# A change to a kernel

A Trainium2 kernel in raw Bass. Each change is traced through the code before it is run; then its result is given, and at the end why.

## The inputs

From the reference program:

~~~python
D_MODEL = 1024
BATCH = 1
SEQ = 256
DEPTH = 1
HEAD_DIM = 64
ATTN_GROUPS = ((128, 1), (512, 4), (2048, 16))
N_GROUPS = len(ATTN_GROUPS)
ATTN_HEADS_PER_GROUP = 4
ATTN_GROUP_WIDTH = ATTN_HEADS_PER_GROUP * HEAD_DIM
Q_BLOCK = 128
ROPE_THETA = 10000.0
RWKV_HEADS = 8
RWKV_WIDTH = RWKV_HEADS * HEAD_DIM
DECAY_LORA = 32
ICLR_LORA = 32
GATE_LORA = 96
RWKV_GN_EPS = 64e-5
D_FF = 4 * D_MODEL
PLE_DIM = 256
NORM_EPS = 1e-6
ATTN_QKV_COLS = 3 * N_GROUPS * ATTN_GROUP_WIDTH
RWKV_SPLITS = (RWKV_WIDTH, 2 * RWKV_WIDTH, 3 * RWKV_WIDTH,
               3 * RWKV_WIDTH + DECAY_LORA, 3 * RWKV_WIDTH + DECAY_LORA + ICLR_LORA)
RWKV_COLS = 3 * RWKV_WIDTH + DECAY_LORA + ICLR_LORA + GATE_LORA
GATE_COLS = 2 * D_MODEL
IN_COLS = ATTN_QKV_COLS + RWKV_COLS + GATE_COLS
SB_HEADS = 4
DSA_HEADS = 4
NSA_HEADS = 4
BRANCH_WIDTH = 4 * HEAD_DIM
IDX_HEADS = 4
IDX_DIM = 64
DSA_TOPK = 256
CMP_LEN = 32
CMP_STRIDE = 16
CMP_HIDDEN = 128
SEL_LEN = 64
SEL_TOPN = 16
WINDOW = 512
def setup_inputs(seed=0):
    out = dict(first_inputs(seed))
    for name, value in second_inputs(seed + 1).items():
        if name != "x":
            out[name + "_2"] = value
    return out
def setup_inputs(seed=0):
    import zlib
    import numpy as np
    out = dict(_drawn_inputs(seed))
    spreads = {}
    factors = {'rwkv_k_k': 6.16,
     'rwkv_k_a': 3.393,
     'rwkv_ln_w': 3.925,
     'rwkv_ln_b': 4.059,
     'mix_post_norm': 3.843,
     'ffn_pre_norm': 4.05,
     'ffn_post_norm': 4.598,
     'ple_post_norm': 4.829,
     'norm_mix_2': 3.307,
     'cmp_pos_k_2': 8.0,
     'cmp_w1_k_2': 3.588,
     'cmp_w2_k_2': 3.198,
     'cmp_pos_v_2': 6.583,
     'norm_mem_q_2': 8.0,
     'norm_mem_kv_2': 8.0,
     'norm_ffn_2': 2.813}
    for name, (base, spread) in spreads.items():
        noise = np.random.default_rng([zlib.crc32(name.encode()), seed]).standard_normal(out[name].shape)
        drawn = base * np.exp(spread * noise) if base else spread * noise
        out[name] = __import__('jax').numpy.asarray(drawn.astype(out[name].dtype))
    for name, factor in factors.items():
        out[name] = (out[name] * factor).astype(out[name].dtype)
    return out
~~~

## The kernel

This version passes the check below. Parts that the changes do not touch are left out, as marked.

~~~python
from contextlib import ExitStack
import itertools
import math
import numpy as np
import concourse.bass as bass
from concourse import mybir
F32 = mybir.dt.float32
F32R = mybir.dt.float32r
ALU = mybir.AluOpType
ACT = mybir.ActivationFunctionType
AX = mybir.AxisListType.X
NEG = -1e30
# ... lines 13 to 95 left out
    def up(self, *name, by=1):
        self.n += by
        assert self.value.setdefault(name, self.n) == self.n, (self.handle, name)
        return self.handle
# ... lines 100 to 113 left out
    def then_inc(self, sem, by=1):
        return self
# ... lines 116 to 122 left out
class Turns:
# ... lines 124 to 155 left out
    def alternate(self, a, b, order):
        more = {"a": True, "b": True}
        while any(more.values()):
            for x in order:
                if more[x]:
                    more[x] = self.go(x, a if x == "a" else b)
                    if more[x]:
                        yield
    def paired(self, a, b):
        more = True
        while self.go("a", a):
            if more:
                more = self.go("b", b)
            yield
        while more:
            more = self.go("b", b)
            if more:
                yield
# ... lines 174 to 204 left out
def program(nc, A, consts, vecs, pt, out):
    with ExitStack() as ctx:
# ... lines 207 to 217 left out
        P = OPE + 2048
# ... lines 219 to 232 left out
        def view(off, n):
            for x, a, b in ((low, 0, P), (mid_, P, P + 11776), (high, P + 11776, P + 31264)):
                if a <= off and off + n <= b:
                    return x[:, off - a:off - a + n]
            assert False, (off, n)
        def view3(off, a, b):
            return view(off, a * b).rearrange("p (a b) -> p a b", a=a)
# ... lines 240 to 255 left out
        def half_of(x, i, n):
            return x[:, i, 512 * n:512 * n + 512]
# ... lines 258 to 265 left out
        sm_at = [(small(2), small(1), small(1)) for _ in range(2)]
# ... lines 267 to 272 left out
        lo = view(P + 2048, 1024)
        pE = view3(OPE, 2, 1024)
        R = P + 11776
        zm = view3(R, 14, 256)
# ... lines 277 to 280 left out
        o_attn = view3(P + 30720, 2, 256)
        o_rwkv = view3(P + 13824, 4, 256)
        E4, CS, CSC, Q4, Qi, Qx, A4, KK, KM = [view(o, 1024) for o in (oE, oCS, oCSC, oQ, oQi, oQx, oA, oKK, oKM)]
        G4, BON, TMP, onez = view(oG, 1024), view(oBON, 1024), view(oBK, 1024), view(oVT, 1024)
        AR = view(oAR, 2048).rearrange("p (c i w t) -> p c i w t", c=4, i=2, w=2)
        VT = view3(oVT, 2, 512)
        BK = view3(oBK, 2, 512)
        zr, zk = zm[:, 0:4, :], zm[:, 4:8, :]
        zk_f, zv_f = view(R + 1024, 1024), view(R + 2048, 1024)
        H0_f = view(R + 3072, 512)
        H0 = H0_f.rearrange("p (c w v) -> p c w v", c=4, w=2)
        LS, L21, XA, XB, TL, UA = [view(P + o, 512) for o in (15360, 15872, 17408, 17920, 18432, 19968)]
# ... lines 293 to 299 stand in the diff
        qk = view3(P + 4096, 12, 256)
        vtok = view3(P + 7168, 2, 768)
        rz1 = [view3(P + 8704 + 1024 * i, 2, 256) for i in range(2)]
        rt1 = [view3(P + 9216 + 1024 * i, 2, 256) for i in range(2)]
        gates_sb = view3(P, 2, 2048)
        at_sm = [view(P + 8704 + 1536 * par, 768) for par in range(2)]
        at_eT = [view(P + 8704 + 1536 * par + 768, 768) for par in range(2)]
        mt = view3(P + 11776, 2, 1024)
        tm = [view(P + 8704 + 512 * i, 512) for i in range(4)]
        mHi, mLo = rview3(P + 25600, 8, 256), rview3(P + 27648, 8, 256)
        H = view3(P + 7168, 2, 1024)
        XN = view3(P + 9216, 2, 1024)
# ... lines 312 to 314 left out
        gain = {"ff": view(P, 1024), "pg": view(P + 1024, 1024), "in2": view(P + 2048, 1024), "fi": view(P + 28672, 1024)}
# ... lines 316 to 331 left out
        Z, SPL, TM = view(P + 26152, 1536), view(P + 27688, 1536), view(P + 29224, 1536)
# ... lines 333 to 335 left out
        for i, (o_rel, o_acc, o_e, o_et) in enumerate(((P + 11264, P + 30760, P + 25128, P + 25640),
                                                       (P + 1536, P + 2560, P + 3392, P + 4416))):
            W = 128 * (i + 1)
            dsa_mem.append((view3(o_rel, 4, W), view(o_acc, W), view(o_acc + W, W), view3(o_e, 4, W), view(o_et, 4 * W)))
        nsa_mem = []
        for i, (o_e, o_et, o_ec, o_etc) in enumerate(((P + 23080, P + 23592, P + 24616, P + 24104),
                                                      (P + 9216, P + 10240, P + 6468, P + 6528))):
            W = 128 * (i + 1)
            nsa_mem.append((view3(o_e, 4, W), view(o_et, 4 * W), view(o_ec, 60).rearrange("p (h n) -> p h n", h=4), view(o_etc, 512)))
        blk = view(P + 4928, 1024).rearrange("p (l n) -> p l n", l=32)
        w1_sb = view3(P + 13824, 32, 128)
        cw2 = view(P + 3072, 256)
        hd = view3(P + 3904, 2, 128)
        hT, hx, hy = [view(P + 5952 + 32 * n, 32) for n in range(3)]
        kc, vc = view(P + 6324, 16), view(P + 6340, 128)
# ... lines 351 to 357 left out
        mem_eT = [view(P + 12800 + 2048 * i, 1024) for i in range(2)]
        hid2 = view3(P + 11776, 22, 256)
        sl = [view(P + 2048 + 256 * i, 256) for i in range(2)]
        def slot_at(n):
            return OPE if n == 6 else OR + 2048 * n
        def slot(n):
            return view(slot_at(n), 2048)
# ... lines 365 to 409 left out
        ST = {"st1": Stream("st1", w_in, slots_1, [s for _, s in slots_1], rview3(OR + 2048 * 3, 8, 256), ulr,
                            [rview(OR + 2048 * 4, 2048), rview(OR + 2048 * 1, 2048)]),
              "st2": Stream("st2", w2in, slots_2, [s for _, s in slots_2], rview3(OR + 2048 * 2, 8, 256), ulr,
                            [rview(OR + 2048 * 4, 2048), rview(OR + 2048 * 1, 2048)]),
              "ff": Stream("ff", None, slots_f, [s for _, s in slots_f], None, None,
                           [rview(P + 24064, 2048), rview(P + 26112, 2048)], rview(P + 19968, 4096)),
              "fn": Stream("fn", None, slots_n, [s for _, s in slots_n], None, None,
                           [rview(P + 21504, 2048), rview(P + 23552, 2048)], rview(P + 17408, 4096))}
        HEAD = {"z": (2, plan_z), "ff": (3, plan_f), "in2": (3, plan_2), "fn": (2, plan_n)}
        DOWN = {"dn1": (A["w_ff_out"][0], hid1, 32, P + 3072, P + 19968), "dn2": (A["w_ffn_out_2"][0], hid2, 22, P + 3072, P + 17408)}
        WO = {"wo1": (A["w_out"][0], [P + 15360 + 2048 * n for n in range(4)], mHi, mLo),
# ... lines 421 to 427 stand in the diff
            count(n) for n in ("id_in", "vec_in", "const_in", "lora_in", "pt_in", "xr_in", "mem_in", "cw2_in", "out_done")]
        w1_in = count("w1_in")
        gain_in = {k: count("gain_" + k) for k in ("ff", "pg", "in2", "fi")}
        slot_in = [count(f"slot_in{n}") for n in range(7)]
        ple_pe, ple_act = count("ple_pe"), count("ple_act")
        seam_pe, seam_act, seam_dve, seam_pool = [count("seam_" + n) for n in ("pe", "act", "dve", "pool")]
        head_pe = count("head_pe")
        z_act, z_dve, z_pool = count("z_act"), count("z_dve"), count("z_pool")
        split_act, split_dve = count("split_act"), count("split_dve")
        main_pe, main_act, main_dve, main_pool = [count("main_" + n) for n in ("pe", "act", "dve", "pool")]
        rope_pe, rope_act, rope_dve, rope_pool = [count("rope_" + n) for n in ("pe", "act", "dve", "pool")]
        rw_pe, rw_act, rw_dve, rw_pool = [count("rwkv_" + n) for n in ("pe", "act", "dve", "pool")]
        at_pe, at_act, at_dve = [count("attn_" + n) for n in ("pe", "act", "dve")]
        up_pe, up_dve = count("up_pe"), count("up_dve")
# ... lines 442 to 457 left out
        def sync_program(e):
# ... lines 459 to 494 left out
            for k in range(2):
                load(("rwkv_up", k), (0, 2)[k], [cols(A["w_rwkv_up"][0], 0, 1024, 2 * k, 2, 0, 1024)], up_pe.at("r", 1, 1))
# ... lines 497 to 501 left out
            q.wait_ge(*up_dve.at("m", 1, 1))
# ... lines 503 to 531 left out
            q.wait_ge(*up_dve.at(1, 1, 1))
# ... lines 533 to 550 left out
            e.dma_start(o_d[:, 1, 512:1024], half_of(XN, 1, 1)).then_inc(out_done.land(1, 1), 16)
            q.wait_ge(*out_done.at(1, 0))
        def tensor_program(e, turns):
            q = Waits(e)
            free = {b: () for b in range(8)}
            pa, pg = itertools.cycle((2, 3, 4)), itertools.cycle((0, 1))
# ... lines 557 to 800 left out
            def gates():
                for r in (2, 3, 0, 1):
                    yield from gate(r, (lambda: rotate("qk", 5, 2, rz1[1])) if r == 2 else nothing)
            rw_bank = itertools.cycle((4, 5, 6, 7))
            def rwkv():
# ... lines 806 to 877 left out
                def normed(i):
# ... lines 879 to 883 left out
                    for c in range(4):
                        t = tr(o[:, 128 * c:128 * c + 128], YC[:, 128 * c:128 * c + 128])
# ... lines 886 to 889 left out
                for i in range(2):
# ... lines 891 to 935 left out
                    def chain():
# ... lines 937 to 998 left out
                    if i == 0:
                        yield from first()
                        yield from turned()
                        yield from chain()
                    else:
                        yield from turns.paired(itertools.chain(first(), chain()), normed(0))
# ... lines 1005 to 1047 left out
                    if i == 0:
                        b = next(rw_bank)
                        o = bank(b)
                        q.wait_ge(*rw_act.at("bk", 1))
                        for h in range(8):
                            c, p, s = h // 2, h % 2, slice(64 * h, 64 * h + 64)
                            oo = o[64 * p:64 * p + 64, 64 * c:64 * c + 64]
                            mm(oo, BK[:, 0, s], U[:, s], True, False)
                            t = mm(oo, BK[:, 1, s], VT[:, 0, s], False, True)
                        t.then_inc(rw_pe.up("h"), 1)
                        free[b] = [rw_dve.at("h", 1)]
                    yield
# ... lines 1060 to 1065 stand in the diff
                        nb = 3 * (i + 1)
                        bs = [next(pa) for _ in range(i + 2)]
                        for b in bs:
                            bank(b)
                        q.wait_ge(*rope_dve.at("qk", 5, "sum"))
                        def score(par, g, b, o):
                            half = half_rows[par]
                            return mm(PSUM[:, bs[b], o:o + W], qk[half, 2 * g + hh, 128 * i:128 * i + 128], qk[half, 6 + 2 * g + hh, 0:W], True, True)
                        if i == 0:
                            for g in range(3):
                                for par in range(2):
                                    t = score(par, g, par, 128 * g)
# ... lines 1078 to 1094 left out
                        for par in range(2):
                            q.wait_ge(*at_dve.at("e", i, hh, par))
                            for b0 in range(0, nb, 4):
# ... lines 1098 to 1100 left out
                                for j in range(k):
                                    t = tr(p[:, 128 * j:128 * j + 128], at_sm[par][:, 128 * (b0 + j):128 * (b0 + j) + 128])
# ... lines 1103 to 1119 left out
            def up(tag, key, K, l, wait, freed, ring=pg):
                for i in range(2):
                    for n in range(2):
                        b = next(ring)
                        p = bank(b)
                        wait(i)
                        for k in range(K):
                            q.wait_ge(*landed(*key(k // 2)))
                            t = mm(p, l[:, k, 128 * i:128 * i + 128],
                                   slot(held(*key(k // 2)))[:, 1024 * (k % 2) + 512 * n:1024 * (k % 2) + 512 * n + 512], k == 0, k == K - 1)
                        t.then_inc(up_pe.up(tag, i, n), 1)
                        free[b] = freed(i, n)
                        yield
            def wait_attention(i):
                q.wait_ge(*at_act.at("o", 1, 1))
            def wait_rwkv(i):
                q.wait_ge(*rw_dve.at("o", i))
# ... lines 1137 to 1144 stand in the diff
            turns.alone(ups)
            turns.alone(turn_parts("wo1", 0, mt, up_dve.at("m", 0, 1)))
            first_rows = block("wo1", 0, (0, 2))
            for _ in range(3):
                turns.go("wo", first_rows)
            turns.beside(first_rows, turn_parts("wo1", 1, mt, up_dve.at("m", 1, 1)), 1)
            turns.beside(block("wo1", 1, (1, 3)), seam("ff", 0), 9)
            def ff_in(tag):
                yield from head(tag, (0, 1, 2), lambda n: [main_dve.at(tag, n)], nothing)
                n = HEAD[tag][0]
                for j in range(len(ST[tag].slots)):
                    if ST[tag].wide(j):
# ... lines 1157 to 1180 left out
            pa2 = itertools.cycle((2, 3, 4))
            def up2(b, ring):
# ... lines 1183 to 1185 left out
                return up(b, lambda k: ("up2", b), 2, oC[:, 2 * b:2 * b + 2, :], wait,
                          lambda i, n: [up_dve.at(b, i, n) if b == 0 else up_dve.at(b, i, n, "read")], ring)
            ups = [up2(0, pg), up2(1, pg), up2(2, itertools.cycle((1, 3, 4)))]
# ... lines 1189 to 1372 left out
            turns.alone(turn_parts("wo2", 0, mt2, up_dve.at(2, 0, 1)))
            def fill():
                yield from turn_parts("wo2", 1, mt2, up_dve.at(2, 1, 1))
# ... lines 1376 to 1409 left out
            pm = [itertools.cycle((2, 3, 4)), itertools.cycle((5, 6, 7))]
# ... lines 1411 to 1475 left out
        def scalar_program(e, turns):
            q = Waits(e)
            pa, pg = itertools.cycle((2, 3, 4)), itertools.cycle((0, 1))
# ... lines 1479 to 1488 left out
            def post_square(tag, i, y):
                for n in range(2):
                    act(half_of(XN, i, n), y[n], ACT.Square, accum=norm_ss[tag, i][:, n:n + 1]).then_inc(seam_act.up(tag, i, "ps", n), 1)
# ... lines 1492 to 1530 left out
            def feature_chunk(st, j, widths, read):
                steps = 1 + len(widths)
                for n in range(steps):
# ... lines 1534 to 1574 left out
            e.dma_start(view(OV, 128), vecs).then_inc(vec_in.land("vec"), 16)
# ... lines 1576 to 1622 left out
            def gate(r):
                def read(i, p):
                    act(gates_sb[:, i, 512 * r:512 * r + 512], p, ACT.Tanh, scale=0.5).then_inc(main_act.up("g1", r, i), 1)
                yield from token_range(st1, GATE_AT[r], 2, read)
            def gates():
                for r in (2, 3, 0, 1):
                    yield from gate(r)
            rw_bank = itertools.cycle((4, 5, 6, 7))
            def rwkv():
# ... lines 1632 to 1683 left out
                def normed(i, p):
# ... lines 1685 to 1688 left out
                    copy(Y, p).then_inc(rw_act.up("y", i), 1)
                    yield
                    q.wait_ge(*rw_dve.at("yd", i))
                    act(YC, Y, ACT.Square).then_inc(rw_act.up("yq", i), 1)
# ... lines 1693 to 1702 left out
                for i in range(2):
# ... lines 1704 to 1707 left out
                    def chain():
                        for lv in range(6):
                            next(rw_bank), next(rw_bank)
                            yield
                            oA, oB = bank(next(rw_bank)), bank(next(rw_bank))
                            q.wait_ge(*rw_pe.at("X", i, lv, 0))
                            if lv < 5:
                                copy(XA, oA).then_inc(rw_act.up("x", i, lv, 0), 1)
                                q.wait_ge(*rw_pe.at("X", i, lv, 1))
                                copy(XB, oB).then_inc(rw_act.up("x", i, lv, 1), 1)
                            else:
                                upper, lower = half_rows
                                q.wait_ge(*rw_pe.at("X", i, lv, 1))
                                copy(XB[lower], oB[lower]).then_inc(rw_act.up("x", i, lv, 1), 1)
                                copy(XA[lower], oA[lower]).then_inc(rw_act.up("xa", i), 1)
                                copy(UA[upper], oA[upper]).then_inc(rw_act.up("x", i, lv, 0), 1)
                            yield
                        next(rw_bank)
                        yield
                        o = bank(next(rw_bank))
                        q.wait_ge(*rw_pe.at("X21", i))
                        copy(XB[half_rows[0]], o[half_rows[0]]).then_inc(rw_act.up("x21", i), 1)
                        yield
                    if i == 0:
                        yield from first()
                        yield from turned()
                        yield from chain()
                    else:
                        yield from turns.paired(itertools.chain(first(), chain()), normed(0, y0))
                    next(rw_bank)
                    yield
                    next(rw_bank)
                    yield
                    p = bank(next(rw_bank))
                    if i == 0:
                        y0 = p
                        next(rw_bank)
                    yield
# ... lines 1746 to 1751 stand in the diff
                        for _ in range(i + 2):
                            next(pa)
                        for par in range(2):
                            q.wait_ge(*at_dve.at("r", i, hh, par, i))
# ... lines 1756 to 1762 stand in the diff
                                p = bank(next(pa))
                                q.wait_ge(*at_pe.at("t", i, hh, par, b0))
                                copy(at_eT[par][:, 128 * b0:128 * (b0 + k)], p[:, 0:128 * k]).then_inc(at_act.up("t", i, hh, par, b0), 1)
                            yield
                        yield
                        p = bank(next(pa))
                        q.wait_ge(*at_pe.at("o", i, hh))
                        copy(o_attn[:, hh, 128 * i:128 * i + 128], p[:, 0:128]).then_inc(at_act.up("o", i, hh), 1)
                        yield
            def up_steps():
                for _ in range(4):
                    yield
            ups = up_steps()
            over = [rw_dve.at("o", 1), rw_pe.at("yt", 1)]
            def rwkv_up():
                for n in range(4):
                    next(rw_bank)
                    if n >= 2:
                        split_wo("wo1", n - 2, *over)
# ... lines 1782 to 1789 stand in the diff
            turns.alone(ups)
            turns.alone(turn_parts("wo1", 0))
            for n in (2, 3):
                split_wo("wo1", n, *over)
            def block():
                for _ in range(8 + 3):
                    yield
            def seam(tag, i, events, y, x_at=None):
                for event in events:
                    q.wait_ge(*event)
                if y is not None:
# ... lines 1801 to 1857 left out
            def seam_ple(i, banks):
# ... lines 1859 to 1861 left out
                for n in range(2):
                    act(half_of(XN, i, n), bank(banks[n]), ACT.Sigmoid).then_inc(seam_act.up("in2", i, "sg", n), 1)
                for n in range(2):
                    q.wait_ge(*seam_dve.at("in2", i, "pe", n))
                    act(half_of(XN, i, n), half_of(pE, i, n), ACT.Square, accum=norm_ss["in2", i][:, n:n + 1]) \
# ... lines 1867 to 1892 left out
            pa2 = itertools.cycle((2, 3, 4))
            ups = [up_steps() for _ in range(3)]
            def gates_main():
                for r in range(6):
                    def read(i, p):
                        if r >= 2:
                            q.wait_ge(*cmp_pe.at("w1", 3, 1))
                        act(half_of(gate2[r // 2], i, r % 2), p, ACT.Tanh, scale=0.5).then_inc(main_act.up("g2", r, i), 1)
# ... lines 1901 to 1932 left out
            def softmax4(done_a, done_d, name, E, nm, den):
                for h in range(4):
                    q.wait_ge(*done_d.at(name[0], h))
                    act(E[:, h, :], E[:, h, :], ACT.Exp, scale=-1.0, bias=nm[:, h:h + 1], accum=den[:, h:h + 1]) \
# ... lines 1937 to 1942 left out
            def dsa(i):
                W = 128 * (i + 1)
                rel, acc, add, E, eT = dsa_mem[i]
                nm, den, rden, m8 = sm_dsa[i]
# ... lines 1947 to 1954 left out
                softmax4(dsa_act[i], dsa_dve[i], ("s", "x"), E, nm, den)
# ... lines 1956 to 1968 left out
            def nsa(i):
                W = 128 * (i + 1)
                E, eT, EC, eTc = nsa_mem[i]
                nm, den, rden, mx = sm_nsa[i]
# ... lines 1973 to 1980 left out
                for br in (1, 2):
                    next(pa2), next(pa2)
                    softmax4(nsa_act[i], nsa_dve[i], (("s", br), ("x", br)), E, nm, den)
# ... lines 1984 to 2027 left out
            pm = [itertools.cycle((2, 3, 4)), itertools.cycle((5, 6, 7))]
            def mem_side(i):
                nm, den, rden = sm_mem[i]
                E, eT = mem_E[i], mem_eT[i]
                next(pm[i]), next(pm[i])
                for h in range(4):
                    q.wait_ge(*mem_dve.at("s", i, h))
                    act(E[:, h, :], E[:, h, :], ACT.Exp, scale=-1.0, bias=nm[:, h:h + 1], accum=den[:, h:h + 1]) \
# ... lines 2036 to 2060 left out
            for n in range(2):
                q.wait_ge(*seam_dve.at("fi", 1, "add", n))
                act(rh[n], halves(half_of(H, 1, n)), ACT.Square, accum=norm_ss["fi", 1][:, n:n + 1]).then_inc(seam_act.up("fi", 1, "sq", n), 1)
            q.wait_ge(*seam_dve.at("fi", 1, "hg", 0))
            q.wait_ge(*seam_pool.at("fi", 1, "nr"))
            act(half_of(XN, 1, 0), half_of(XN, 1, 0), ACT.Identity, scale=norm_ss["fi", 1][:, 4:5]).then_inc(seam_act.up("fi", 1, "y"), 1)
            q.wait_ge(*seam_act.at("fi", 1, "y"))
            e.dma_start(o_d[:, 1, 0:512], half_of(XN, 1, 0)).then_inc(out_done.land(1, 0), 16)
        def vector_program(e, turns):
            q = Waits(e)
            pa, pg = itertools.cycle((2, 3, 4)), itertools.cycle((0, 1))
# ... lines 2072 to 2076 left out
            def stt(o, a, s, b, op0, op1):
                return e.scalar_tensor_tensor(out=o, in0=a, scalar=s, in1=b, op0=op0, op1=op1)
            def norm(tag, i, src, dst):
                ss, rs = norm_ss[tag, i][:, 3:4], norm_ss[tag, i][:, 4:5]
                q.wait_ge(*seam_act.at(tag, i, "ns"))
                ts(rs, ss, 1.0 / 1024, EPS, ALU.mult, ALU.add).then_inc(seam_dve.up(tag, i, "nm"), 1)
                q.wait_ge(*seam_pool.at(tag, i, "nr"))
                ts(dst, src, rs, None, ALU.mult, None).then_inc(seam_dve.up(tag, i, "xn"), 1)
            def post_norm(tag, i, y, h, hsrc):
# ... lines 2086 to 2092 left out
                for n in range(2):
                    c = slice(512 * n, 512 * n + 512)
                    stt(XN[:, i, c], y[n], rs, gain[tag][:, c], ALU.mult, ALU.mult).then_inc(seam_dve.up(tag, i, "pt", n), 1)
# ... lines 2096 to 2104 left out
            def turn_parts(tag, i):
                a = slice(128 * i, 128 * i + 128)
                for b in range(2):
                    n = 5 + (2 * i + b) % 3
                    q.wait_ge(*wo_act.at(tag, "th", i, b))
                    stt(WO[tag][3][:, 4 * b:4 * b + 4, a], quarters(bank(n)), 1.0 if tag == "pg" else 0.5,
# ... lines 2111 to 2191 left out
            def z_read(s):
                pieces = [(64, 0, 1), (96, 1, 1)] if s == 0 else [(128, 0, 2)]
                for n, (p, j, m) in enumerate(pieces):
                    q.wait_ge(*z_act.at(s, n))
                    for h in range(m):
                        c = 2 * order_z[s] + j + h
                        stt(zm[0:p, c, :], ZS[s % 2][0:p, j + h, 0:256], vec("rwkv_mu", c, 1, p), ZT[s % 2][0:p, j + h, :],
# ... lines 2199 to 2224 left out
            def gates():
                for r in (2, 3, 0, 1):
                    yield from gate(r, (lambda: rotate1(5)) if r == 2 else nothing)
            rw_bank = itertools.cycle((4, 5, 6, 7))
            def rwkv():
# ... lines 2230 to 2272 left out
                for c in range(4):
                    s = slice(256 * c, 256 * c + 256)
                    q.wait_ge(*z_dve.at(c))
                    stt(E4[:, s], zm[:, c, :], vec("rwkv_r_k", c), KM[:, s], ALU.mult, ALU.mult).then_inc(rw_dve.up("rk", c), 1)
# ... lines 2277 to 2291 left out
                for c in range(4):
                    stt(AR[:, c, :, 0, :], v42(KK)[:, c], -1.0, v42(Qx)[:, c], ALU.mult, ALU.mult).then_inc(rw_dve.up("ar", c), 1)
# ... lines 2294 to 2314 left out
                def normed(i):
                    mean, var = gn[i]
                    q.wait_ge(*rw_act.at("y", i))
                    e.tensor_reduce(mean, h8(Y), AX, ALU.add).then_inc(rw_dve.up("m1", i), 1)
# ... lines 2319 to 2321 left out
                    tt(h8(Y), h8(Y), bc(mean, 64), ALU.subtract).then_inc(rw_dve.up("yd", i), 1)
# ... lines 2323 to 2325 left out
                    e.tensor_reduce(var, h8(YC), AX, ALU.add).then_inc(rw_dve.up("v1", i), 1)
# ... lines 2327 to 2331 left out
                    tt(h8(YC), h8(Y), bc(var, 64), ALU.mult).then_inc(rw_dve.up("yc", i), 1)
# ... lines 2333 to 2341 left out
                for i in range(2):
# ... lines 2343 to 2363 left out
                    def chain():
                        for lv in range(6):
                            msk = const(C_LV + 128 * (lv - 1) if lv else C_M0, 128)
                            for g in range(2):
                                o = bank(next(rw_bank))
                                r = half_rows[g]
                                q.wait_ge(*rw_pe.at("T", i, lv, g))
                                tt(h8(TL[r]), h8(o[r]), rep(msk[r, r], 8), ALU.mult).then_inc(rw_dve.up("T", i, lv, g), 1)
                            yield
                            next(rw_bank), next(rw_bank)
                            yield
                        o = bank(next(rw_bank))
                        q.wait_ge(*rw_pe.at("S", i))
                        e.tensor_copy(TL[half_rows[1]], o[half_rows[1]]).then_inc(rw_dve.up("S", i), 1)
                        yield
                        next(rw_bank)
                        yield
                    if i == 0:
                        yield from first()
                        yield from turned()
                        yield from chain()
                    else:
                        yield from turns.paired(itertools.chain(first(), chain()), normed(0))
# ... lines 2387 to 2390 left out
                    o = bank(next(rw_bank))
                    q.wait_ge(*rw_pe.at("u", i))
                    e.tensor_copy(U, o).then_inc(rw_dve.up("u", i), 1)
                    yield
                    next(rw_bank)
                    if i == 0:
                        hb = bank(next(rw_bank))[:, 0:256].rearrange("p (c v) -> p c v", c=4)
                        q.wait_ge(*rw_pe.at("h"))
                        q.wait_ge(*rw_act.at("f"))
                        q.wait_ge(*rw_pool.at("h0"))
                        for p in range(2):
                            g = half_rows[p]
# ... lines 2403 to 2414 stand in the diff
                        bs = [bank(next(pa)) for _ in range(i + 2)]
                        for par in range(2):
                            sm = at_sm[par]
                            nm, den, rden = sm_at[par]
                            q.wait_ge(*at_pe.at("s", i, hh, par))
                            if i == 0:
                                pieces = [(bs[par][:, 0:384].rearrange("p (g t) -> p g t", g=3),
                                           ma.rearrange("p (g w t) -> p g w t", g=3, w=2)[:, :, 1, :],
                                           sm[:, 0:384].rearrange("p (g t) -> p g t", g=3))]
                            elif par == 0:
                                pieces = [(bs[0], ma[:, 0:512], sm[:, 0:512]), (bs[1][:, 0:256], ma[:, 512:768], sm[:, 512:768])]
                            else:
                                pieces = [(bs[1][:, 256:512], ma[:, 0:256], sm[:, 0:256]), (bs[2], ma[:, 256:768], sm[:, 256:768])]
                            for n, (ps, mask, dst) in enumerate(pieces):
                                if n:
                                    q.wait_ge(*at_dve.at("r", i, hh, par, n - 1))
# ... lines 2431 to 2441 stand in the diff
                            yield
                        yield
                        next(pa)
                        yield
            def up(tag, events, read, ring=pg):
                for i in range(2):
                    for n in range(2):
                        p = bank(next(ring))
                        q.wait_ge(*up_pe.at(tag, i, n))
                        for event in events:
# ... lines 2452 to 2470 stand in the diff
            turns.alone(ups)
            turns.alone(turn_parts("wo1", 0))
            for n in (2, 3):
                split_wo("wo1", n)
            def block():
                for _ in range(8 + 3):
                    yield
            def seam(tag, i, banks):
                q.wait_ge(*xr_in.at("xr"))
                post_norm(tag, i, [bank(b) for b in banks], H, xr)
                norm(tag, i, H[:, i, :], XN[:, i, :])
# ... lines 2482 to 2496 left out
            def relu2_wide(n, b):
                sums("ff", n, b)
                q.wait_ge(*main_dve.at("ff", n, "x"))
                stt(hid1[:, 2 * n:2 * n + 2, :], rl[n % 2], 0.0, rl[n % 2], ALU.max, ALU.mult).then_inc(main_dve.up("ff", n), 1)
# ... lines 2501 to 2544 left out
            def seam_ple(i):
                q.wait_ge(*ple_act.at(1, 1))
                for n in range(2):
                    q.wait_ge(*seam_act.at("in2", i, "sg", n))
                    tt(half_of(pE, i, n), half_of(pE, i, n), half_of(XN, i, n), ALU.mult).then_inc(seam_dve.up("in2", i, "pe", n), 1)
                post_norm("in2", i, [half_of(pE, i, 0), half_of(pE, i, 1)], H, H)
# ... lines 2551 to 2578 left out
            pa2 = itertools.cycle((2, 3, 4))
            def read_up2(b):
                def read(i, n, p):
                    m, g = half_of(mt2, i, n), half_of(gate2[b], i, n)
                    stt(g, g, 1.0, p, ALU.add, ALU.mult).then_inc(up_dve.up(b, i, n, *(["read"] if b else [])), 1)
                    if b:
                        q.wait_ge(*up_dve.at(b, i, n, "read"))
                        q.wait_ge(*up_dve.at(b - 1, i, n))
                        tt(m, m, g, ALU.add).then_inc(up_dve.up(b, i, n), 1)
                return read
            ups = [up(b, [main_act.at("g2", 2 * b + 1, 1)], read_up2(b), pg if b < 2 else itertools.cycle((1, 3, 4))) for b in range(3)]
# ... lines 2590 to 2597 left out
            def stick():
                st = const(C_ST, 384)
                p0, p1 = [bank(next(pa2)) for _ in range(2)], bank(next(pa2))
                for par in range(2):
                    q.wait_ge(*stick_pe.at("s", par))
                    stt(z4[:, par::2, 0:256], halves(p0[par]), 0.125, rep(st[:, 0:256], 2), ALU.mult, ALU.add) \
                        .then_inc(stick_dve.up("z", par, 0), 1)
                q.wait_ge(*stick_pe.at("s", 2))
                for par in range(2):
                    stt(z4[:, par::2, 256:384], halves(p1)[:, par, :].rearrange("p (h t) -> p h t", h=2), 0.125, rep(st[:, 256:384], 2),
# ... lines 2608 to 2611 left out
                stt(SPL, Z, 0.0, TM, ALU.max, ALU.add).then_inc(stick_dve.up("sp"), 1)
# ... lines 2613 to 2627 left out
            def softmax4(done_a, done_d, done_p, name, E, banks, W, mask, nm, den, rden, gate):
                for h in range(4):
                    q.wait_ge(*done_p.at(name[0], h % 2))
                    o = 256 * (h // 2)
                    e.tensor_tensor_reduce(E[:, h, :], banks[h % 2][:, o:o + W], mask, -0.125, 3e38, ALU.add, ALU.min, nm[:, h:h + 1]) \
                        .then_inc(done_d.up(name[0], h), 1)
                q.wait_ge(*done_a.at(name[1], 3))
                e.reciprocal(rden, den).then_inc(done_d.up(name[2], "r"), 1)
                q.wait_ge(*done_d.at(name[2], "r"))
                if gate is not None:
                    tt(rden, rden, gate, ALU.mult).then_inc(done_d.up(name[2], "g"), 1)
                    q.wait_ge(*done_d.at(name[2], "g"))
                tt(E, E, bc(rden, W), ALU.mult).then_inc(done_d.up(name[2]), 1)
# ... lines 2641 to 2644 left out
            def dsa(i):
                W = 128 * (i + 1)
                rel, acc, add, E, eT = dsa_mem[i]
                nm, den, rden, m8 = sm_dsa[i]
# ... lines 2649 to 2656 left out
                for h in range(4):
                    if h:
                        q.wait_ge(*done.at("acc", h - 1))
                    stt(acc[:, 0:W], rel[:, h, 0:W], wsc[:, 4 * i + h:4 * i + h + 1], src, ALU.mult, ALU.add).then_inc(done.up("acc", h), 1)
# ... lines 2661 to 2677 left out
                softmax4(dsa_act[i], done, dsa_pe[i], ("s", "x", "e"), E, banks, W, add[:, 0:W], nm, den, rden, None)
# ... lines 2679 to 2686 left out
            def nsa_keys():
# ... lines 2688 to 2704 left out
                stt(hT, hy, 1.0, hT, ALU.add, ALU.mult).then_inc(cmp_dve.up("h"), 1)
# ... lines 2706 to 2710 left out
            def nsa(i):
                W = 128 * (i + 1)
                E, eT, EC, eTc = nsa_mem[i]
                nm, den, rden, mx = sm_nsa[i]
# ... lines 2715 to 2717 left out
                for par in range(2):
                    p = bank(next(pa2))
                    q.wait_ge(*nsa_pe[i].at("c", par))
                    stt(EC[:, par::2, :], p[:, 0:32].rearrange("p (h n) -> p h n", h=2)[:, :, 0:15], 0.125,
# ... lines 2722 to 2742 left out
                for br in (1, 2):
# ... lines 2744 to 2746 left out
                    softmax4(nsa_act[i], done, nsa_pe[i], (("s", br), ("x", br), ("e", br)), E, banks, W, msk, nm, den, rden, gi[:, :, br])
# ... lines 2748 to 2773 left out
            def seam_add(tag, i, event, banks, name):
                q.wait_ge(*event)
                for n in range(2):
                    tt(half_of(H, i, n), half_of(H, i, n), bank(banks[n]), ALU.add).then_inc(seam_dve.up(tag, i, "add", n), 1)
# ... lines 2778 to 2795 left out
            pm = [itertools.cycle((2, 3, 4)), itertools.cycle((5, 6, 7))]
            def mem_side(i):
                nm, den, rden = sm_mem[i]
# ... lines 2799 to 2801 left out
                for h in range(4):
                    q.wait_ge(*mem_pe.at("s", i, h % 2))
                    o = 256 * (h // 2)
                    e.tensor_tensor_reduce(E[:, h, :], banks[h % 2][:, o:o + 256], zero, -0.125, 3e38, ALU.add, ALU.min, nm[:, h:h + 1]) \
                        .then_inc(mem_dve.up("s", i, h), 1)
                q.wait_ge(*mem_act.at("x", i, 3))
                e.reciprocal(rden, den).then_inc(mem_dve.up("r", i), 1)
                q.wait_ge(*mem_dve.at("r", i))
                tt(E, E, bc(rden, 256), ALU.mult).then_inc(mem_dve.up("e", i), 1)
# ... lines 2811 to 2828 left out
            def final(i, banks):
                ss, rs = norm_ss["fi", i][:, 3:4], norm_ss["fi", i][:, 4:5]
                q.wait_ge(*down_pe.at("dn2", i, 21))
                for n in range(2):
                    tt(half_of(H, i, n), half_of(H, i, n), bank(banks[n]), ALU.add).then_inc(seam_dve.up("fi", i, "add", n), 1)
                q.wait_ge(*seam_act.at("fi", i, "ns"))
                ts(rs, ss, 1.0 / 1024, EPS, ALU.mult, ALU.add).then_inc(seam_dve.up("fi", i, "nm"), 1)
                q.wait_ge(*seam_pool.at("fi", i, "nr"))
                q.wait_ge(*gain_in["fi"].at("gain"))
                stt(XN[:, i, :], H[:, i, :], rs, gain["fi"], ALU.mult, ALU.mult).then_inc(seam_dve.up("fi", i, "y"), 1)
            def last_half(n, b):
                tt(half_of(H, 1, n), half_of(H, 1, n), bank(b), ALU.add).then_inc(seam_dve.up("fi", 1, "add", n), 1)
                q.wait_ge(*seam_dve.at("fi", 1, "add", n))
                tt(half_of(XN, 1, n), half_of(H, 1, n), gain["fi"][:, 512 * n:512 * n + 512], ALU.mult).then_inc(seam_dve.up("fi", 1, "hg", n), 1)
# ... lines 2843 to 2853 left out
            stt(ss[:, 4:5], ss[:, 1:2], 1.0 / 1024, ss[:, 2:3], ALU.mult, ALU.add).then_inc(seam_dve.up("fi", 1, "nm"), 1)
            q.wait_ge(*seam_dve.at("fi", 1, "hg", 1))
            q.wait_ge(*seam_pool.at("fi", 1, "nr"))
            ts(half_of(XN, 1, 1), half_of(XN, 1, 1), ss[:, 4:5], None, ALU.mult, None).then_inc(seam_dve.up("fi", 1, "y"), 1)
        def gpsimd_program(e, turns):
# ... lines 2859 to 2896 left out
            def steps(n):
                for _ in range(n):
                    yield
# ... lines 2900 to 2903 left out
            for i in range(2):
                root("x", i, "nr", "nm", 4)
# ... lines 2906 to 2908 left out
            turns.alone(steps(2))
            st1 = ST["st1"]
            turns.beside(head("z", st1, nothing, nothing), steps(2), 1)
# ... lines 2912 to 2922 left out
            def gates():
                for r in (2, 3, 0, 1):
                    yield from gate(r, nothing)
            def rwkv():
# ... lines 2927 to 2930 left out
                yield from steps(6)
# ... lines 2932 to 2938 left out
                yield from steps(13)
                def normed(i):
                    yield from steps(2)
                    var = gn[i][1]
                    q.wait_ge(*rw_dve.at("v2", i))
                    tt(var, var, mh.broadcast_to([128, 8]), ALU.pow).then_inc(rw_pool.up("v", i), 1)
                    yield
                    yield from steps(4)
                for i in range(2):
                    if i == 0:
                        q.wait_ge(*rw_pool.at("h0"))
                        q.wait_ge(*rw_dve.at("kt"))
                        e.memset(UA[half_rows[1]], 0.0).then_inc(rw_pool.up("ua"), 1)
                        yield from steps(4 + 2 + 14)
                    else:
                        yield from turns.paired(steps(4 + 14), normed(0))
                    yield from steps(3)
# ... lines 2956 to 2967 stand in the diff
            turns.alone(ups)
            turns.alone(steps(2))
            def seam(tag, i, post, more=3):
                if post:
                    root(tag, i, "pr", "pm", 2)
                root(tag, i, "nr", "nm", 4)
                yield from steps(3)
            first_rows = steps(11)
            for _ in range(3):
                turns.go("wo", first_rows)
            turns.beside(first_rows, steps(2), 1)
            turns.beside(steps(11), seam("ff", 0, True), 9)
# ... lines 2980 to 2984 left out
            def seam_gate(i):
                root("pg", i, "pr", "pm", 2)
                yield from steps(3)
            turns.beside(ff_in("ff"), seam("ff", 1, True), 4)
            turns.beside(steps(4), seam_gate(0), 3)
            turns.beside(steps(11), seam_gate(1), 8)
            turns.beside(steps(11), seam("in2", 0, True), 10)
# ... lines 2992 to 3005 left out
            ups = [steps(4) for _ in range(3)]
# ... lines 3007 to 3011 left out
            def nsa_keys():
# ... lines 3013 to 3020 left out
                yield from steps(3)
                yield steps(8), steps(8)
            turns.drive(gates_main(), nsa_keys(), steps(8), steps(8), steps(8))
# ... lines 3024 to 3026 left out
            turns.alone(steps(2))
            def fill():
                yield from steps(2)
                for i in range(2):
                    root("mk", i, "nr", "nm", 4)
                yield
            def two_norms():
                rows = seam("mq", 0, False)
                next(rows)
                yield from steps(7)
                yield from rows
            first_rows = steps(11)
# ... lines 3039 to 3041 left out
            turns.beside(steps(11), two_norms(), 3)
            turns.beside(steps(4), seam("mq", 1, False), 5)
            turns.alone(steps(4))
            sides = [steps(3), steps(3)]
# ... lines 3046 to 3048 left out
            turns.alone(steps(2))
            turns.beside(steps(2), seam("fn", 0, False), 99)
            turns.beside(ff_in("fn"), seam("fn", 1, False), 2)
            root("fi", 0, "nr", "nm", 4)
            turns.alone(steps(4))
            root("fi", 1, "nr", "nm", 4)
# ... lines 3055 to 3062 left out
        for f, turns in zip((gpsimd_program, scalar_program, tensor_program, vector_program), logs):
            f(Blank(), turns)
        for turns in logs:
# ... lines 3066 to 3112 left out
~~~

## The check

Each version is built for the chip and then run in the instruction-level simulator with its race detector on. The run must end, and the outputs must be finite and agree with the reference within bounds. A version can fail by a data race, a semaphore race, a deadlock, NaN or inf, wrong values, a read of memory that it has not written, or a refusal by the build. The simulator fills memory that was never written with NaN and refuses most reads of bytes that still belong to an earlier tile.

## Change 1, to the kernel above

~~~diff
--- before.py
+++ after.py
@@ -293,7 +293,7 @@
         LR = view(P + 18944, 1024)
         MN = [view(P + 16384, 1024), view(R, 1024)]
         RHS, U = view(oKK, 512), view(oKK + 512, 512)
-        Y, YC = view(R + 1024, 512), view(R + 1536, 512)
+        Y, YC = view(P + 20480, 512), view(P + 20992, 512)
         LS4, L214 = [x.rearrange("p (c w t) -> p c w t", c=4, w=2) for x in (LS, L21)]
         LR4 = LR.rearrange("p (c w t) -> p c w t", c=4, w=2)
         MN4 = [x.rearrange("p (c w t) -> p c w t", c=4, w=2) for x in MN]
@@ -421,7 +421,7 @@
               "pg": (A["w_ple_gate"][0], [P + 11776, P + 13824, P + 15872, P + 3072], gh, gl),
               "wo2": (A["w_out_2"][0], [P + 26152, P + 28200, P + 19968, P + 17920], m2Hi, m2Lo)}
         def order_1():
-            return itertools.chain("msmsm" * 12, "msmsmsm" * 16, "mmsmmsmsmsmsms", itertools.cycle("ms"))
+            return itertools.chain("msmsm" * 12, "msmsmsm" * 5, "ms" * 35, "mssss", itertools.cycle("ms"))
         ple_in = [count("ple_in0"), count("ple_in1")]
         x_in = [count("x_in0"), count("x_in1")]
         id_in, vec_in, const_in, lora_in, pt_in, xr_in, mem_in, cw2_in, out_done = [
@@ -1060,6 +1060,7 @@
                 yield from normed(1)
                 yield from up("r", lambda k: ("rwkv_up", k), 4, o_rwkv, wait_rwkv, lambda i, n: [up_dve.at("r", i, n)], rw_bank)
             def attention():
+                yield
                 for i in range(2):
                     for hh in range(2):
                         W = 128 * (i + 1)
@@ -1137,8 +1138,8 @@
             ups = up("a", lambda k: ("attn_up",), 2, o_attn, wait_attention, lambda i, n: [up_dve.at("a", i, n)])
             def fills():
                 yield from qkv()
-                yield from turns.alternate(gates(), attention(), "aab")
-                for _ in range(2):
+                yield from turns.paired(gates(), attention())
+                for _ in range(4):
                     turns.go("up", ups)
                     yield
             turns.mix(fills(), rwkv(), order_1())
@@ -1746,6 +1747,7 @@
                 yield from normed(1, p)
                 yield from rwkv_up()
             def attention():
+                yield
                 for i in range(2):
                     for hh in range(2):
                         W, nb = 128 * (i + 1), 3 * (i + 1)
@@ -1756,7 +1758,8 @@
                             s = at_sm[par][:, 0:3 * W]
                             act(s, s, ACT.Exp, scale=-1.0, bias=sm_at[par][0][:, i:i + 1], accum=sm_at[par][1]) \
                                 .then_inc(at_act.up("x", i, hh, par), 1)
-                            yield
+                        yield
+                        yield
                         for par in range(2):
                             for b0 in range(0, nb, 4):
                                 k = min(4, nb - b0)
@@ -1782,8 +1785,8 @@
                     yield
             def fills():
                 yield from qkv()
-                yield from turns.alternate(gates(), attention(), "aab")
-                for _ in range(2):
+                yield from turns.paired(gates(), attention())
+                for _ in range(4):
                     turns.go("up", ups)
                     yield
             turns.mix(fills(), rwkv(), order_1())
@@ -2403,12 +2406,15 @@
                             tt(H0[g, :, p, :], hb[g], bc(fct[g, :], 64), ALU.mult).then_inc(rw_dve.up("h", p), 1)
                     yield
                 yield from normed(1)
+                yield from rwkv_up()
+            def rwkv_up():
                 for n, _ in enumerate(up("r", [main_act.at("g1", 3, 1)], read_r, rw_bank)):
                     if n >= 2:
                         split_wo("wo1", n - 2)
                     yield
             def attention():
                 ma = const(C_MA, 768)
+                yield
                 for i in range(2):
                     for hh in range(2):
                         W, nb = 128 * (i + 1), 3 * (i + 1)
@@ -2431,11 +2437,15 @@
                                     q.wait_ge(*at_pe.at("s", i, hh, 1))
                                 e.tensor_tensor_reduce(dst, ps, mask, -0.125, 3e38 if n == 0 else nm[:, n - 1:n], ALU.add, ALU.min,
                                                        nm[:, n:n + 1]).then_inc(at_dve.up("r", i, hh, par, n), 1)
+                        yield
+                        for par in range(2):
+                            sm = at_sm[par]
+                            nm, den, rden = sm_at[par]
                             q.wait_ge(*at_act.at("x", i, hh, par))
                             e.reciprocal(rden, den).then_inc(at_dve.up("rd", i, hh, par), 1)
                             q.wait_ge(*at_dve.at("rd", i, hh, par))
                             ts(sm[:, 0:3 * W], sm[:, 0:3 * W], rden, None, ALU.mult, None).then_inc(at_dve.up("e", i, hh, par), 1)
-                            yield
+                        yield
                         for par in range(2):
                             for b0 in range(0, nb, 4):
                                 next(pa)
@@ -2452,19 +2462,19 @@
                             q.wait_ge(*event)
                         read(i, n, p)
                         yield
+            def read_a(i, n, p):
+                stt(half_of(mt, i, n), half_of(gates_sb, i, n), 1.0, p, ALU.add, ALU.mult).then_inc(up_dve.up("a", i, n), 1)
             def read_r(i, n, p):
-                stt(half_of(mt, i, n), half_of(gates_sb, i, 2 + n), 1.0, p, ALU.add, ALU.mult).then_inc(up_dve.up("r", i, n), 1)
-            def read_a(i, n, p):
                 x = tm[2 * i + n]
-                stt(x, half_of(gates_sb, i, n), 1.0, p, ALU.add, ALU.mult).then_inc(up_dve.up("a", i, n), 1)
+                stt(x, half_of(gates_sb, i, 2 + n), 1.0, p, ALU.add, ALU.mult).then_inc(up_dve.up("r", i, n), 1)
                 q.wait_ge(*up_dve.at("a", i, n))
                 q.wait_ge(*up_dve.at("r", i, n))
                 tt(half_of(mt, i, n), half_of(mt, i, n), x, ALU.add).then_inc(up_dve.up("m", i, n), 1)
             ups = up("a", [main_act.at("g1", 1, 1)], read_a)
             def fills():
                 yield from qkv()
-                yield from turns.alternate(gates(), attention(), "aab")
-                for _ in range(2):
+                yield from turns.paired(gates(), attention())
+                for _ in range(4):
                     turns.go("up", ups)
                     yield
             turns.mix(fills(), rwkv(), order_1())
@@ -2956,12 +2966,12 @@
                 yield from normed(1)
                 yield from steps(4)
             def attention():
-                yield from steps(24)
+                yield from steps(25)
             ups = steps(4)
             def fills():
                 yield from qkv()
-                yield from turns.alternate(gates(), attention(), "aab")
-                for _ in range(2):
+                yield from turns.paired(gates(), attention())
+                for _ in range(4):
                     turns.go("up", ups)
                     yield
             turns.mix(fills(), rwkv(), order_1())
~~~

### Trace

1. The hunks in order.
 - `Y, YC` move from `R + 1024`/`R + 1536` (P+12800..13824) to P+20480..21504.
 - `order_1` gets a new merge string.
 - Tensor `attention` gains a leading `yield`. Its `fills` uses `paired` and four `up` steps.
 - Scalar `attention` gains the leading `yield`. Both exps fall in one step, then two yields. Its `fills` changes likewise.
 - Vector: `rwkv_up` is split out as a generator, and `attention` gains the leading `yield`. Both reduce passes come first, then both reciprocal/scale passes. `read_a` now writes `mt`, and `read_r` writes `tm` and does the "m" sum.
 - Gpsimd: 25 steps and the same `fills`.

2. Why move `Y`? `mt = view3(P + 11776, 2, 1024)` covers P+11776..13824. The old `Y`, `YC` lay on row 1 of it. `read_a` now writes `mt` before `normed(1)` need be over, so with the old place the merge order would have to keep the two apart. The new place lies inside `high` (P+11776..P+31264), so the `view` assertion holds. Named neighbours: `UA` is P+19968..20480 and ends exactly where `Y` begins; `LR` ends at 19968, `XB` at 18432. No overlap with them.

3. Is P+20480..21504 dead when `copy(Y, p)` first runs for i=0? The offsets `oE` to `oVT` are in lines left out, so which 1024-wide array (if any) sits there cannot be read. This stays open as a residual risk.

4. Does a later user collide with `Y`? The `wo1` places are P+15360+2048n; n=2 covers 19456..21504, thus all of `Y` and `YC`. On ScalarE the split calls carry `over = [rw_dve.at("o", 1), rw_pe.at("yt", 1)]`. "yt" 1 is named for the turn of `YC` for i=1, its last reader, and "o" 1 follows `normed(1)`. n=2 and 3 are split only after `turns.alone(turn_parts("wo1", 0))`. On VectorE the split comes after its own `normed(1)`. The body of `split_wo` is left out, but the passed events cover the new range too.

5. `mt` row 0 is P+11776..12800, which is also `MN[1] = view(R,1024)`. Can `read_a(0,0)` overwrite it while the i=1 chain reads it? `read_a` follows `q.wait_ge(*up_pe.at("a", 0, 0))`. Matmuls complete in program order per the Trainium skill's TensorE page, so the question is where the a-step stands against the rwkv steps.
 The new string gives 12×(3m,2s) = 36/24, 5×(4m,3s) = 20/15, 35/35, then 1/4: 92 m and 78 s. The old one gave 36/24, 64/48, 8/6: 108/78. The s total is the same, 78.
 Printed gpsimd rwkv steps: 6+13, i=0 20+3, i=1 18+3, `normed(1)` 7, up 4, together 74, with a few lines left out. With 78 in all, the i=1 solve ends at about 67, `normed(1)` takes 68..74 and the four "r" steps are 75..78.

6. Where do the "a" steps fall? If `fills` is 92 long, they are m 89..92. m 89 is the 33rd of the 35 "ms" pairs, with s at 24+15+32 = 71 already taken: beyond the i=1 solve, within `normed(1)`. `MN[1]` is then dead in TensorE order. The other parts of `zm` under `mt` are inputs of the preparation, also earlier. The length of `qkv` and `gate` is left out, so 92 is inferred from the string's shape, not proved.

7. Can VectorE hang on itself? `read_r` waits `up_dve.at("a", i, n)`, incremented by the same engine in `read_a`. If "r" came first in the VectorE stream, it would wait for ever. "mssss" places one last m ahead of four s: at s = 24+15+35 = 74 the rwkv generator has just ended `normed(1)`, and the 92nd m is the fourth "a" step. Then the four "r" steps follow, each with its "a" already issued. The totals of steps 5 and 6 agree, so the cycle does not arise if the left-out generators have those lengths. The same string drives all four engines.

8. Attention begins too early? TensorE waits `rope_dve.at("qk", 5, "sum")`, which rotation 5 gives inside gate 2. Old order "aab": gate, gate, attention. New `paired`: gate, empty attention step, gate, first real attention step. Again two gate steps precede it on each engine.

9. Do step counts match? Vector per (i,hh): reduce 1, scale 1, two transpose steps, 1, 1 = 6. Scalar: exp 1, empty 1, two, 1, 1 = 6. Four blocks plus the leading one = 25, as gpsimd's `steps(25)`. `pa` draws are i+2 for scores, then per transpose block, then one, in unchanged order on Scalar and Vector; TensorE draws are untouched.

10. The regrouped softmax, i=0, hh=0: Vector reduces par 0 then par 1 after `at_pe.at("s", i, hh, par)`. Scalar waits `at_dve.at("r", i, hh, par, i)` for each, then exps. Vector next step waits "x", runs the reciprocal, waits "rd", scales and increments "e". TensorE waits "e". `nm, den, rden` and `at_sm` are rebound per par, so both pars can be live. For i=1 par 0 takes banks bs[0], bs[1] and par 1 bs[1], bs[2]; the retained `at_pe.at("s", i, hh, 1)` wait keeps the read of bs[1] behind its writer. The next hh reduces into `at_sm` only after the next "s", issued after the transposes that read it. Vector waited "x" before that too, so `nm` is free. No Vector step waits for a Scalar step placed later.

11. `tm` is P+8704..10752, over `at_sm` and `at_eT`. `read_r` writes it with no attention event of its own. Who orders it? The preceding `read_a` waited `up_pe.at("a", ...)`; that matmul came after `wait_attention` (`at_act.at("o", 1, 1)`) and after all TensorE reads of `at_sm` and `at_eT`. Given step 7's order, it closes.

12. The sum: `x` done by the "r" wait, `mt` by the "a" wait, then `tt` into `mt` increments "m". Gate halves: `read_a` takes columns i,n with `g1` 1,1; `read_r` takes 2+n with `g1` 3,1, the pairing as before. Each product appears once, so values hold. `turn_parts` and the queue wait on "m", whose last increment is still m(1,1). `XN` shares `tm`, but Scalar's first square follows `turn_parts("wo1", 1)`, whose transposes waited m(1,1).

13. Banks: "a" uses 0/1, released by `up_dve` "a"; "r" uses 4..7, released by `up_dve` "r" through `free`. Scores stay on 2..4. No ring was changed. New operands are SBUF, PSUM and fp32 as before, one PSUM input per instruction, so the build has no new ground to refuse.

14. Weighing: no printed line fails. The riskiest new accesses are `read_a` into `mt` over `MN[1]`, closed by `up_pe.at("a", 0, 0)` with the merge counts, and `Y` at P+20480, whose earlier occupant is unseen. Move, order string and role swap fit one another. The forecast is a pass; if it fails, a race or stale bytes at P+20480 is likeliest.

Verdict before the run: it passes the check (chance of passing: 75 in 100).

### Result

The version passed the check. It also gave the right result on a Trainium2 chip.

## Why change 1 passed

A near version deadlocked:

~~~text
DeadlockException: Deadlock detected!
simulate(): machine quiescent with 41 timeline(s) still parked — deadlock:
  core 0 I-113: parked on SemWait { wait: SyncWait { sync_type: semaphore, id: 153, ant_name: Some("up_dve"), wait_mode: sem_ge_imm, wait_value: Some(11), wait_reg: None }, receive_overhead_ns: 0 }
  core 0 I-3775: parked on SemWait { wait: SyncWait { sync_type: semaphore, id: 153, ant_name: Some("up_dve"), wait_mode: sem_ge_imm, wait_value: Some(12), wait_reg: None }, receive_overhead_ns: 12 }
[cut]
~~~

From that version to this one:

~~~diff
--- before.py
+++ after.py
@@ -422,5 +422,5 @@
               "wo2": (A["w_out_2"][0], [P + 26152, P + 28200, P + 19968, P + 17920], m2Hi, m2Lo)}
         def order_1():
-            return itertools.chain("msmsm" * 12, "msmsmsm" * 5, "ms" * 35, "ssss", itertools.cycle("ms"))
+            return itertools.chain("msmsm" * 12, "msmsmsm" * 5, "ms" * 35, "mssss", itertools.cycle("ms"))
         ple_in = [count("ple_in0"), count("ple_in1")]
         x_in = [count("x_in0"), count("x_in1")]
~~~

The change swaps roles: `read_a` now writes `mt`, while `read_r` writes `tm`, waits `up_dve.at("a", i, n)` and adds. Both run on VectorE, so that wait is safe only if each "a" step precedes its "r" step in VectorE's program. By the code, the string in `order_1` decides this.

With `"mssss"` the finite part gives 36+20+35+1 = 92 m and 24+15+35+4 = 78 s. The 92nd m stands before the last four s, the "r" steps. `up_dve` then counts four "a", then r and m four times: m(1,1) is 12.

The near version has `"ssss"`: 91 m come before the last four s. Three "a" steps give 1 to 3, then r and m alternate from 4: r(1,1) is 10, m(1,1) is 11, and a(1,1) comes last as 12. `read_r` for (1,1) waits for 12 before adding, and the only increment to 12 stands behind it on the same engine. The message shows one wait at 12, likely this one, and one at 11, likely a waiter on `up_dve.at("m", 1, 1)`. The message gives only the semaphore and values; the pairing is computed from the printed calls. The one added m removes the cycle.

The trace in hindsight. The forecast was right. Step 7 decided it: it named the self-wait and the last m of `"mssss"` that averts it. The near run's values 11 and 12 agree with its placing of the four "a" and four "r" steps. Recounted: 92/78 new, 108/78 old, s = 71 before m 89, 74 printed gpsimd steps, 25 attention steps. Steps 5 to 7 rested on left-out lengths of `qkv`, `gate` and part of `rwkv`, inferred from the string. Step 3 left the earlier occupant of P+20480 open, step 4 the body of `split_wo`, and step 12 left-out Scalar seam lines. The pass found no fault in these; the chip's right result shows no harm in that run, without proving the order there.

To carry over. When a change swaps which of two merged generators waits on the other's increment on the same engine, count the merge string up to each pair and check that the producer's step is issued before the consumer's.
